# A change to a kernel

A Trainium2 kernel in raw Bass. Each change is traced through the code before it is run; then its result is given, and at the end why.

## The inputs

From the reference program:

~~~python
D_MODEL = 1024
BATCH = 1
SEQ = 1024
DEPTH = 1
HEAD_DIM = 64
N_HEADS_SB = 4
N_HEADS_DIL = 4
N_HEADS_FOX = 4
W_SB = N_HEADS_SB * HEAD_DIM
W_DIL = N_HEADS_DIL * HEAD_DIM
W_FOX = N_HEADS_FOX * HEAD_DIM
CONV_WIDTH = D_MODEL - W_SB - W_DIL - W_FOX
N_CONV_GROUPS = 4
CONV_K = 3
DIL_PATTERNS = ((128, 1), (512, 4), (2048, 16))
BLOCK_Q = 128
REL_BUCKETS = 32
REL_MAX_DIST = 2048
D_FF = ((8 * D_MODEL + 3 * 256 - 1) // (3 * 256)) * 256
PROJ_WIDTH = 3 * W_SB + 3 * W_DIL + 3 * W_FOX + 3 * CONV_WIDTH + N_HEADS_FOX
DN_ALPHA = (2 * DEPTH) ** 0.25
DN_BETA = (8 * DEPTH) ** -0.25
LN_EPS = 1e-5
kernel_name = "hybrid_parallel_sb_dilated_fox_shortconv"
_drawn_inputs = setup_inputs
def setup_inputs(seed: int = 0) -> dict:
    key = jax.random.key(seed)
    ks = jax.random.split(key, 13)
    f32 = jnp.float32
    nrm = lambda k, shape, s: jax.random.normal(k, shape, f32) * s
    return {
        "x": jax.random.normal(ks[0], (BATCH, SEQ, D_MODEL), f32),
        "w_in": nrm(ks[1], (DEPTH, D_MODEL, PROJ_WIDTH), D_MODEL ** -0.5),
        "f_bias": 1.0 + nrm(ks[2], (DEPTH, N_HEADS_FOX), 0.1),
        "conv_w": nrm(ks[3], (DEPTH, CONV_K, CONV_WIDTH), CONV_K ** -0.5),
        "w_out": nrm(ks[4], (DEPTH, D_MODEL, D_MODEL), D_MODEL ** -0.5 * DN_BETA),
        "rel_bias": nrm(ks[5], (REL_BUCKETS, N_HEADS_DIL), 0.1),
        "ln1_g": 1.0 + nrm(ks[6], (DEPTH, D_MODEL), 0.02),
        "ln1_b": nrm(ks[7], (DEPTH, D_MODEL), 0.02),
        "w_gate": nrm(ks[8], (DEPTH, D_MODEL, D_FF), D_MODEL ** -0.5),
        "w_up": nrm(ks[9], (DEPTH, D_MODEL, D_FF), D_MODEL ** -0.5),
        "w_down": nrm(ks[10], (DEPTH, D_FF, D_MODEL), D_FF ** -0.5 * DN_BETA),
        "ln2_g": 1.0 + nrm(ks[11], (DEPTH, D_MODEL), 0.02),
        "ln2_b": nrm(ks[12], (DEPTH, D_MODEL), 0.02),
    }
def setup_inputs(seed=0):
    import zlib
    import numpy as np
    out = dict(_drawn_inputs(seed))
    spreads = {}
    factors = {'f_bias': 53.888, 'rel_bias': 8.0, 'ln1_b': 2.751, 'ln2_g': 8.015, 'ln2_b': 8.174}
    for name, (base, spread) in spreads.items():
        noise = np.random.default_rng([zlib.crc32(name.encode()), seed]).standard_normal(out[name].shape)
        drawn = base * np.exp(spread * noise) if base else spread * noise
        out[name] = __import__('jax').numpy.asarray(drawn.astype(out[name].dtype))
    for name, factor in factors.items():
        out[name] = (out[name] * factor).astype(out[name].dtype)
    return out
~~~

## The kernel

This version passes the check below. Parts that the changes do not touch are left out, as marked.

~~~python
from contextlib import ExitStack
import concourse.bass as bass
import numpy as np
from concourse import mybir
F32 = mybir.dt.float32
F32R = mybir.dt.float32r
BF16 = mybir.dt.bfloat16
ACT = mybir.ActivationFunctionType
ALU = mybir.AluOpType
P = 128
S = 1024
D = 1024
KC = D // P
ST = S // P
HALF = 512
HD = 64
SCALE = HD ** -0.5
FF = 2816
FC = FF // P
GROUPS = FC // 2
PAIRED = (GROUPS - 3) // 2
GATES = 4
W_KIND = 3 * 256
CONV0 = 3 * W_KIND
GATE0 = CONV0 + 3 * 256
ALPHA = 2.0 ** 0.25
EPS = 1e-5
MASKED = 1e30
BUCKETS, MAX_DIST = 32, 2048
SB, DIL, FOX = 0, 1, 2
VW = 192
TAB = 1279
TOEP = 1152
def bucket_starts():
    d = np.arange(S)
    exact = BUCKETS // 2
    nf = np.maximum(d, 1).astype(np.float32)
    large = exact + (np.log(nf / np.float32(exact)) / np.float32(np.log(MAX_DIST / exact))
                     * np.float32(BUCKETS - exact)).astype(np.int32)
    b = np.where(d < exact, d, np.minimum(large, BUCKETS - 1))
    return [(int(k), int(np.argmax(b == k))) for k in range(BUCKETS) if (b == k).any()]
def layer(nc, x, w_in, f_bias, conv_w, w_out, rel_bias, ln1_g, ln1_b, w_gate, w_up, w_down,
          ln2_g, ln2_b, out):
    x, out = x[0], out[0]
    w_in, w_out, w_gate, w_up, w_down = w_in[0], w_out[0], w_gate[0], w_up[0], w_down[0]
    qk_scr = nc.dram_tensor("qk_scr", [6, 2, P, 2, S], F32, kind="Internal").ap()
    v_scr = nc.dram_tensor("v_scr", [6, P, 2, ST, VW], F32, kind="Internal").ap()
    tab_scr = nc.dram_tensor("tab_scr", [4, TAB], F32, kind="Internal").ap()
    cum_scr = nc.dram_tensor("cum_scr", [4, S], F32, kind="Internal").ap()
    X_Q = 2 * ST
    KIND_Q = 12
    PROJ_UNITS = 6 * 3
    CONV_ORDER = [("b", 0), ("c", 0), ("b", 1), ("h", 0), ("c", 1), ("h", 1), ("f", 0)]
    CONV_COL = {"b": CONV0, "c": CONV0 + 256, "h": CONV0 + 512}
    STEPS = [(pr, h, g) for pr in range(6) for h in range(2) for g in (0, 2, 1, 3)]
    NS = len(STEPS)
    CUM = [0]
    for _, _, g in STEPS:
        CUM.append(CUM[-1] + g + 1)
    QUANTA = [(s, j) for s in range(NS) for j in range(STEPS[s][2] + 1)]
    TILES = [(s, a) for s in range(2, NS) for a in range(2)]
    def on_dve(s, a):
        return kind(s) == SB and STEPS[s][2] >= 2 and a == 1
    def finished(s, a, dve):
        return sum(on_dve(r, b) == dve for r in range(s + 1) for b in range(2) if (r, b) <= (s, a))
    def start(s, a):
        return CUM[s - 2] + min(a, STEPS[s - 2][2])
    def kind(s):
        return STEPS[s][0] // 2
    def width(s):
        return (2 * STEPS[s][2] + 2) * P
    persistent, early, attn, late = ExitStack(), ExitStack(), ExitStack(), ExitStack()
    with persistent:
        def sb(stack, name, shape, dt=F32):
            return stack.enter_context(nc.sbuf_tensor(name, shape, dt))
        def sem(name):
            return persistent.enter_context(nc.semaphore(name))
        act_hi = sb(persistent, "act_hi", [P, KC, S], F32R)
        act_lo = sb(persistent, "act_lo", [P, KC, S], F32R)
        ident = sb(persistent, "ident", [P, P])
        ident_bf = sb(persistent, "ident_bf", [P, P], BF16)
        eps_t = sb(persistent, "eps_t", [P, 1])
        to_attn = ExitStack()
        q_st, kh_st, kl_st, v_t = [], [], [], []
        def stacks(stack, par):
            for lst, nm in ((q_st, "q_st"), (kh_st, "kh_st"), (kl_st, "kl_st")):
                lst.append([sb(stack, f"{nm}{par}{h}", [P, S], F32R) for h in range(2)])
            v_t.append(sb(stack, f"v_t{par}", [P, 2, ST, VW], F32R))
        stacks(to_attn, 0)
        conv_out = sb(to_attn, "conv_out", [P, 2, S])
        masks = sb(to_attn, "masks", [P, 2, 2, 256], BF16)
        raw = sb(early, "raw", [P, 3, D])
        w_hi = sb(early, "w_hi", [P, 3, D], F32R)
        w_lo = sb(early, "w_lo", [P, 3, D], F32R)
        stg = sb(early, "stg", [P, 4, 2, HALF], F32R)
        stg_v = sb(early, "stg_v", [P, 2, 2, 2, 2, VW], F32R)
        scratch = sb(early, "scratch", [P, 4, D])
        conv_u = sb(early, "conv_u", [P, S + 2])
        gate_f = sb(early, "gate_f", [GATES, S])
        gate_e = sb(early, "gate_e", [GATES, S])
        conv_wt = sb(early, "conv_wt", [P, 3, 2])
        rel_t = sb(early, "rel_t", [4, BUCKETS])
        fb_t = sb(early, "fb_t", [4, 1])
# ... lines 104 to 107 left out
        rest = [sb(attn, f"rest{n}", [P, 2, S]) for n in range(2)]
        pt_hi = sb(attn, "pt_hi", [P, 3, 2, 256], F32R)
        pt_lo = sb(attn, "pt_lo", [P, 3, 2, 256], F32R)
        bias_t = sb(attn, "bias_t", [P, 2, TOEP])
        negmax = sb(attn, "negmax", [P, 8])
        den = sb(attn, "den", [P, 8])
        rden = sb(attn, "rden", [P, 8])
# ... lines 115 to 130 left out
        psA = persistent.enter_context(nc.psum_tensor("psA", [P, 4, HALF], F32))
        psB = persistent.enter_context(nc.psum_tensor("psB", [P, 4, HALF], F32))
# ... lines 133 to 137 left out
        q_done, q_hi, q_lo = sem("q_done"), sem("q_hi"), sem("q_lo")
        stored_qk = [sem(f"stored_qk{i}") for i in range(4)]
        stored_v = [sem(f"stored_v{i}") for i in range(2)]
        gap_zeroed = sem("gap_zeroed")
        tab_ready, tab_stored = sem("tab_ready"), sem("tab_stored")
        conv_done, conv_act, conv_dve = sem("conv_done"), sem("conv_act"), sem("conv_dve")
        conv_ready = sem("conv_ready")
        gate_step = sem("gate_step")
        cum_ready, cum_stored = sem("cum_ready"), sem("cum_stored")
        qkv_loaded = [sem("qkv_loaded0"), sem("qkv_loaded1")]
        bias_loaded = [sem("bias_loaded0"), sem("bias_loaded1")]
        z_ready, z_read_act, z_read_dve = sem("z_ready"), sem("z_read_act"), sem("z_read_dve")
        exp_done, rden_ready, probs_ready = sem("exp_done"), sem("rden_ready"), sem("probs_ready")
        probs_ready_dve = sem("probs_ready_dve")
        rest_scanned = sem("rest_scanned")
        pt_ready, pt_hi_done, pt_lo_done = sem("pt_ready"), sem("pt_hi_done"), sem("pt_lo_done")
        pv_done, o_hi, o_lo = sem("pv_done"), sem("o_hi"), sem("o_lo")
        conv_split = sem("conv_split")
        raw3_loaded = [sem(f"raw3_loaded{i}") for i in range(3)]
        w3hi_ready, w3lo_ready = sem("w3hi_ready"), sem("w3lo_ready")
# ... lines 158 to 166 left out
        def in_unit(col):
            return w_in[:, col].rearrange("(k p) n -> p k n", p=P)
        def as_chunks(slot):
            return slot.rearrange("p (k n) -> p k n", k=KC)
        block = persistent.enter_context(nc.Block())
        @block.sync
        def _(sp):
# ... lines 174 to 180 left out
            QK_COL = [0, 256, 128, 384]
            def load_qk(col, slot):
                sp.dma_start(as_chunks(raw[:, slot, :]), in_unit(col)).then_inc(raw_loaded[slot], 16)
            def load_v(kind_i, half, slot):
                rows = w_in[half * HALF:(half + 1) * HALF, bass.ds(kind_i * W_KIND + 512, 256)]
                sp.dma_start(raw[:, slot, :].rearrange("p (k n) -> p k n", k=4),
                             rows.rearrange("(k p) n -> p k n", p=P)).then_inc(raw_loaded[slot], 16)
# ... lines 188 to 197 left out
            with sp.Fori(0, 3) as i:
                for c in range(6):
# ... lines 200 to 215 left out
                    elif c == 5:
                        for v in range(4):
                            sp.wait_ge(q_lo, 12 * i + (X_Q + 8 + v + 1))
                            for pr in range(2):
                                sp.dma_start(
                                    v_scr[bass.ds(2 * i + pr, 1), :, :, 2 * v:2 * v + 2, :]
                                    .rearrange("a p t s n -> (a p) t (s n)"),
                                    stg_v[:, v % 2, :, pr, :, :].rearrange("p t s n -> p t (s n)").bitcast(F32))\
                                  .then_inc(stored_v[v % 2], 16)
            for c in range(3, 7):
                u = PROJ_UNITS + c
# ... lines 227 to 242 left out
            def load_pair(pr):
                par = pr % 2
                for h in range(2):
                    for which, part, stride, dst in ((0, 0, S, q_st), (1, 0, 0, kh_st), (1, 1, 0, kl_st)):
                        at = ((pr * 2 + which) * P + h * HD) * 2 * S + part * S
                        sp.dma_start(dst[par][h][:, :].bitcast(F32),
                                     bass.AP(qk_scr.tensor, at, [[stride, 2], [2 * S, HD], [1, S]]))\
                          .then_inc(qkv_loaded[par], 16)
                sp.dma_start(v_t[par][:, :, :, :].bitcast(F32), v_scr[pr]).then_inc(qkv_loaded[par], 16)
            def load_bias(hd):
                if hd < 8:
                    src = bass.AP(tab_scr.tensor, (hd - 4) * TAB, [[1, P], [1, TOEP]])
                    dst = bias_t[:, hd % 2, :]
                else:
                    src = bass.AP(cum_scr.tensor, (hd - 8) * S, [[0, P], [1, S]])
                    dst = bias_t[:, hd % 2, 0:S]
                sp.dma_start(dst, src).then_inc(bias_loaded[hd % 2], 16)
            load_pair(0)
            sp.wait_ge(tab_stored, 16)
            sp.wait_ge(cum_ready, 1)
            sp.dma_start(cum_scr, gate_e[:, :]).then_inc(cum_stored, 16)
            sp.wait_ge(cum_stored, 16)
            sp.wait_ge(conv_ready, 4)
# ... lines 266 to 268 left out
            for pr in range(2, 6):
                sp.wait_ge(pv_done, CUM[8 * (pr - 1)])
                load_pair(pr)
                for hd in (2 * pr, 2 * pr + 1) if pr > 2 else ():
                    sp.wait_ge(z_read_dve, 8 * (hd - 2 - 4) + 8)
                    load_bias(hd)
            sp.wait_ge(pv_done, CUM[8 * 5])
            def slot_free(u):
                if isinstance(u, int) and u < 3:
                    return
                sp.wait_ge(w3hi_ready, u - 2)
                sp.wait_ge(w3lo_ready, u - 2)
# ... lines 281 to 295 left out
            def load_gu(u, slot, w, chunk):
                slot_free(u)
                sp.dma_start(as_chunks(raw3[:, slot, :]),
                             w[:, bass.ds(chunk * P, P)].rearrange("(k p) n -> p k n", p=P))\
                  .then_inc(raw3_loaded[slot], 16)
            def load_dn(u, slot, chunk):
                slot_free(u)
                sp.dma_start(raw3[:, slot, :], w_down[bass.ds(chunk * P, P), :])\
                  .then_inc(raw3_loaded[slot], 16)
# ... lines 305 to 307 left out
            def load_group(it, j):
                at = 12 + 6 * j
                load_gu(12 * it + at, at % 3, w_gate, 4 * it + (2 * j + 2))
                load_gu(12 * it + (at + 1), (at + 1) % 3, w_up, 4 * it + (2 * j + 2))
                load_dn(12 * it + (at + 2), (at + 2) % 3, 4 * it + 2 * j)
                load_dn(12 * it + (at + 3), (at + 3) % 3, 4 * it + (2 * j + 1))
                load_gu(12 * it + (at + 4), (at + 4) % 3, w_gate, 4 * it + (2 * j + 3))
                load_gu(12 * it + (at + 5), (at + 5) % 3, w_up, 4 * it + (2 * j + 3))
# ... lines 316 to 337 left out
        def _(pool):
            pool.memset(ident[:, :], 0.0).then_inc(consts_ready, 1)
            pool.wait_ge(consts_ready, 1)
            pool.affine_select(out=ident[:, :], in_=ident[:, :], compare_op=ALU.not_equal, fill=1.0,
                               base=0, pattern=[[-1, P]], channel_multiplier=1).then_inc(consts_ready, 1)
            pool.memset(stg_v[:, :, :, :, :, HD:P].rearrange("p s t r k n -> p (s t r k) n").bitcast(F32),
                        0.0).then_inc(gap_zeroed, 1)
            pool.memset(conv_u[:, 0:2], 0.0).then_inc(gap_zeroed, 1)
            pool.memset(eps_t[:, :], EPS).then_inc(gap_zeroed, 1)
            pool.wait_ge(consts_ready, 2)
            pool.tensor_copy(ident_bf[:, :], ident[:, :]).then_inc(consts_ready, 1)
            pool.memset(masks[:, :, :, :].rearrange("p a b n -> p (a b n)"), 0.0).then_inc(consts_ready, 1)
            pool.wait_ge(consts_ready, 4)
            for strict in range(2):
                for a in range(2):
# ... lines 353 to 356 left out
            def split_lo(u, slot, n_loaded):
                pool.wait_ge(raw_loaded[slot], n_loaded)
                pool.wait_ge(whi_ready, u + 1)
                pool.tensor_tensor(w_lo[:, slot, :], raw[:, slot, :], w_hi[:, slot, :].bitcast(F32),
                                   ALU.subtract).then_inc(wlo_ready, 1)
            with pool.Fori(0, 3) as i:
                for c in range(6):
# ... lines 364 to 367 left out
            for ch in range(2):
                pool.wait_ge(q_hi, X_Q + 3 * KIND_Q + ch + 1)
                pool.tensor_tensor(act_lo[:, 6 + ch, :], conv_out[:, ch, :],
                                   act_hi[:, 6 + ch, :].bitcast(F32), ALU.subtract).then_inc(conv_split, 1)
            def probabilities(s, a):
                t, W = 2 * s + a, width(s)
                p = probs[s % 3][:, a, 0:W]
                if kind(s) == SB:
                    pool.wait_ge(rest_scanned, t + 1)
                    pool.tensor_tensor(p[:, 0:W - 1], p[:, 0:W - 1], rest[s % 2][:, a, 1:W], ALU.mult)\
                        .then_inc(probs_ready, 1)
                else:
                    pool.wait_ge(rden_ready, t - 32 + 1)
                    pool.tensor_tensor(p, p, rden[:, t % 8:t % 8 + 1].broadcast_to([P, W]), ALU.mult)\
                        .then_inc(probs_ready, 1)
            def split3_lo(u, slot, n_loaded):
                pool.wait_ge(raw3_loaded[slot % 3], n_loaded)
                pool.wait_ge(w3hi_ready, u + 1)
                pool.tensor_tensor(w3_lo[:, slot, :], raw3[:, slot % 3, :], w3_hi[:, slot, :].bitcast(F32),
                                   ALU.subtract).then_inc(w3lo_ready, 1)
            for s in range(NS):
                for a in range(2):
                    if not on_dve(s, a):
                        probabilities(s, a)
            for u in range(12):
                split3_lo(u, u % 6, 16 * (u // 3 + 1))
            with pool.Fori(0, PAIRED) as it:
                for c in range(12):
# ... lines 396 to 399 left out
        def _(act):
            def split_hi(slot, n_loaded):
                act.wait_ge(raw_loaded[slot], n_loaded)
                act.activation(w_hi[:, slot, :], raw[:, slot, :], ACT.Copy).then_inc(whi_ready, 1)
            for Q in range(X_Q):
                st, h = divmod(Q, 2)
# ... lines 406 to 410 left out
                   .then_inc(q_hi, 1)
            for c in (1, 2):
                split_hi(c, 16)
            act.wait_ge(gap_zeroed, 1)
            with act.Fori(0, 3) as i:
                for c in range(6):
                    if c < 4:
                        for n in range(2):
                            Q = 2 * c + n
# ... lines 420 to 424 left out
                    elif c == 5:
                        for v in range(4):
                            act.wait_ge(q_done, 12 * i + (X_Q + 8 + v + 1))
                            if v >= 2:
                                act.wait_ge(stored_v[v % 2], 64 * i + 32)
                            for pr in range(2):
                                op = act.activation(
                                    stg_v[:, v % 2, 0, pr, :, :]
                                    .rearrange("p s (w n) -> p s w n", n=HD)[:, :, 0:3:2, :],
                                    psA[:, v, :].rearrange("p (s r w n) -> p s r w n", s=2, r=2, w=2)
                                    [:, :, pr, :, :], ACT.Copy)
                            op.then_inc(q_hi, 1)
# ... lines 437 to 443 left out
            for c, (what, ch) in enumerate(CONV_ORDER):
                for n in range(2):
# ... lines 446 to 455 left out
                    act.activation(conv_b[:, ch, cols] if what == "b" else conv_c[:, cols], bank,
                                   ACT.Copy).then_inc(conv_act, 1)
                if c + 3 < len(CONV_ORDER):
                    u = PROJ_UNITS + c + 3
# ... lines 460 to 462 left out
            def softmax_part(s, a):
                t, W = 2 * s + a, width(s)
                p = probs[s % 3][:, a, 0:W]
                if kind(s) == SB:
                    z = psA[:, 2 * a:2 * a + 2, :].rearrange("p b n -> p (b n)")[:, 0:W]
                    if s >= 3:
                        act.wait_ge(pt_ready, CUM[s - 2])
                    elif s == 2:
                        act.wait_ge(conv_split, 2)
                    act.wait_ge(z_ready, t + 1)
                    act.activation(p, z, ACT.Sigmoid, scale=-1.0)
                    if s >= 2:
                        if on_dve(s - 2, a):
                            act.wait_ge(probs_ready_dve, finished(s - 2, a, True))
                        else:
                            act.wait_ge(probs_ready, finished(s - 2, a, False))
                    act.activation(rest[s % 2][:, a, 0:W], z, ACT.Sigmoid).then_inc(z_read_act, 1)
                else:
                    act.wait_ge(z_read_dve, t - 32 + 1)
                    act.activation(p, p, ACT.Exp, bias=negmax[:, t % 8:t % 8 + 1], scale=-1.0,
                                   accum_out=den[:, t % 8:t % 8 + 1]).then_inc(exp_done, 1)
            def transposed_hi(s, j):
                k = CUM[s] + j
                act.wait_ge(pt_ready, k + 1)
                if k >= 3:
                    act.wait_ge(pv_done, k - 2)
                act.activation(pt_hi[:, k % 3, :, :].rearrange("p b n -> p (b n)"), psB[:, k % 2, :],
                               ACT.Copy).then_inc(pt_hi_done, 1)
            def mixed_hi(s):
                pr, h, g = STEPS[s]
                act.wait_ge(pv_done, CUM[s + 1])
                lanes = slice(h * HD, (h + 1) * HD)
                act.activation(act_hi[lanes, pr, g * 256:(g + 1) * 256], psB[lanes, 2 + s % 2, 0:256],
                               ACT.Copy).then_inc(o_hi, 1)
            def split3_hi(slot, n_loaded):
                act.wait_ge(raw3_loaded[slot % 3], n_loaded)
                act.activation(w3_hi[:, slot, :], raw3[:, slot % 3, :], ACT.Copy).then_inc(w3hi_ready, 1)
            for s in range(2):
                for a in range(2):
                    softmax_part(s, a)
                if s == 0:
                    for ch in range(2):
                        act.wait_ge(conv_ready, 2 * ch + 2)
                        act.activation(act_hi[:, 6 + ch, :], conv_out[:, ch, :], ACT.Copy)\
                           .then_inc(q_hi, 1)
            act.activation(gate_e[:, :], gate_f[:, :], ACT.Abs).then_inc(gate_step, 1)
            act.wait_ge(gate_step, 3)
            act.activation(gate_e[:, :], gate_e[:, :], ACT.Exp, scale=-1.0).then_inc(gate_step, 1)
            act.wait_ge(gate_step, 4)
            act.activation(gate_e[:, :], gate_e[:, :], ACT.Ln, bias=1.0).then_inc(gate_step, 1)
            for k, (s, j) in enumerate(QUANTA):
                transposed_hi(s, j)
                for r, a in TILES:
                    if start(r, a) + (0 if kind(r) == SB else 1) == k:
                        softmax_part(r, a)
                for r in range(NS):
                    if CUM[r + 1] + 1 == k:
                        mixed_hi(r)
                if CUM[NS - 2] <= k < CUM[NS - 2] + 3:
                    split3_hi(k - CUM[NS - 2], 16)
            mixed_hi(NS - 1)
            def split3(u):
                if u >= 6:
                    act.wait_ge(wo_done, ST if u < 10 else 2 * ST)
                split3_hi(u % 6, 16 * (u // 3 + 1))
            def ln_root(n, st):
                act.wait_ge(ln_stats, n + 1)
                act.activation(std[:, st % 2, 0:1], mv[:, st % 2, 1:2], ACT.Sqrt, bias=eps_t[:, 0:1])\
                   .then_inc(ln_std, 1)
            def x1_hi_part(st):
                for h in range(2):
                    q = 2 * st + h
                    act.wait_ge(x1_t, q + 1)
                    act.activation(act_hi[:, 4 * h:4 * h + 4, st * P:(st + 1) * P],
                                   psB[:, q % 4, :].rearrange("p (k n) -> p k n", k=4), ACT.Copy)\
                       .then_inc(x1_hi, 1)
                act.activation(y[:, st, :], y[:, st, :], ACT.Copy, scale=ALPHA).then_inc(x1_scaled, 1)
            for u in range(3, 10):
                split3(u)
# ... lines 542 to 546 left out
            for u in range(10, 14):
                split3(u)
            def gated_unit(n_gu, par, ch):
                for n in range(2):
                    act.wait_ge(gu_done, n_gu + n + 1)
                    act.activation(silu_t[:, n, :], psA[:, 2 * n, :], ACT.Silu).then_inc(silu_done, 1)
                for n in range(2):
                    act.wait_ge(h_done, n_gu + n + 1)
                    act.activation(h_hi[:, par, ch, n * HALF:(n + 1) * HALF], h_t[:, n, :], ACT.Copy)\
                       .then_inc(hhi_done, 1)
            gated_unit(0, 0, 0)
            gated_unit(2, 0, 1)
            def group(it, j):
                for m in range(3):
                    for c in range(2):
                        u = 12 + 6 * j + 2 * m + 2 + c
                        split3_hi(u % 6, 64 * it + 16 * (u // 3 + 1))
                    if m != 1:
                        gated_unit(8 * it + (4 + 4 * j + m), (j + 1) % 2, m // 2)
# ... lines 566 to 576 left out
        def _(dve):
            chained = [0]
            def chain(op):
                chained[0] += 1
                op.then_inc(dve_step, 1)
                dve.wait_ge(dve_step, chained[0])
            for Q in range(X_Q):
# ... lines 584 to 586 left out
                dve.tensor_tensor(act_lo[part], psA[:, Q % 4, :].rearrange("p (k n) -> p k n", k=4),
                                  act_hi[part].bitcast(F32), ALU.subtract).then_inc(q_lo, 1)
            tab = conv_out[0:4].rearrange("p a n -> p (a n)")[:, 0:TAB]
            base = conv_u[0:4, 2:2 + S]
# ... lines 591 to 602 left out
                chain(dve.tensor_scalar(tab[:, lo + TAB - S:hi + 1 + TAB - S:step], base[:, lo:hi + 1:step],
                                        -float(np.log(count)), None, ALU.add))
            dve.memset(base, 0.0).then_inc(tab_ready, 1)
            dve.wait_ge(gap_zeroed, 1)
            with dve.Fori(0, 3) as i:
                for c in range(4):
                    for n in range(2):
                        Q = 2 * c + n
# ... lines 611 to 619 left out
                for v in range(4):
                    dve.wait_ge(q_hi, 12 * i + (X_Q + 8 + v + 1))
                    for pr in range(2):
                        heads = [stg_v[:, v % 2, part, pr, :, :]
                                 .rearrange("p s (w n) -> p s w n", n=HD)[:, :, 0:3:2, :]
                                 for part in range(2)]
                        op = dve.tensor_tensor(
                            heads[1], psA[:, v, :].rearrange("p (s r w n) -> p s r w n", s=2, r=2, w=2)
                            [:, :, pr, :, :], heads[0].bitcast(F32), ALU.subtract)
                    op.then_inc(q_lo, 1)
            dve.wait_ge(tab_stored, 16)
            dve.wait_ge(gap_zeroed, 3)
            n_act = {("c", 0): 2, ("c", 1): 6}
            for c, (what, ch) in enumerate(CONV_ORDER):
                if what != "h":
# ... lines 635 to 652 left out
            def scores_min(s, a):
# ... lines 654 to 664 left out
                dve.wait_ge(z_ready, t + 1)
                dve.wait_ge(pt_ready, CUM[s - 2])
                if g == 0 and a == 0:
                    dve.wait_ge(bias_loaded[hd % 2], 16 * ((hd - 4) // 2 + 1))
# ... lines 669 to 672 left out
            def shares(s, a):
                t, W = 2 * s + a, width(s)
                if kind(s) == SB:
                    r = rest[s % 2][:, a, 0:W]
                    dve.wait_ge(z_read_act, t + 1)
                    dve.tensor_tensor_scan(r[:, ::-1], r[:, ::-1], r[:, ::-1], 1.0, ALU.mult, ALU.bypass)\
                       .then_inc(rest_scanned, 1)
                    if on_dve(s, a):
                        p = probs[s % 3][:, a, 0:W - 1]
                        dve.wait_ge(rest_scanned, t + 1)
                        dve.tensor_tensor(p, p, r[:, 1:W], ALU.mult).then_inc(probs_ready_dve, 1)
                else:
                    c = slice(t % 8, t % 8 + 1)
                    dve.wait_ge(exp_done, t - 32 + 1)
                    dve.reciprocal(rden[:, c], den[:, c]).then_inc(rden_ready, 1)
            def transposed_lo(s, j):
                k = CUM[s] + j
                dve.wait_ge(pt_hi_done, k + 1)
                dve.tensor_tensor(pt_lo[:, k % 3, :, :].rearrange("p b n -> p (b n)"), psB[:, k % 2, :],
                                  pt_hi[:, k % 3, :, :].rearrange("p b n -> p (b n)").bitcast(F32),
                                  ALU.subtract).then_inc(pt_lo_done, 1)
            def mixed_lo(s):
                pr, h, g = STEPS[s]
                dve.wait_ge(o_hi, s + 1)
                lanes = slice(h * HD, (h + 1) * HD)
                dve.tensor_tensor(act_lo[lanes, pr, g * 256:(g + 1) * 256], psB[lanes, 2 + s % 2, 0:256],
                                  act_hi[lanes, pr, g * 256:(g + 1) * 256].bitcast(F32), ALU.subtract)\
                   .then_inc(o_lo, 1)
            for s in range(2):
                for a in range(2):
                    shares(s, a)
# ... lines 704 to 708 left out
            for k, (s, j) in enumerate(QUANTA):
# ... lines 710 to 715 left out
                        shares(r, a)
                for r in range(NS):
                    if CUM[r + 1] + 1 == k:
                        mixed_lo(r)
            mixed_lo(NS - 1)
            ln_chained = [0]
            def ln_chain(op):
                ln_chained[0] += 1
                op.then_inc(ln_step, 1)
                dve.wait_ge(ln_step, ln_chained[0])
            def ln_moments(st):
                for n in range(2):
                    op = dve.bn_stats(stats[:, st % 2, n, :], y[:, st, n * HALF:(n + 1) * HALF])
                ln_chain(op)
                dve.bn_aggr(mv[:, st % 2, :], stats[:, st % 2, :, :]).then_inc(ln_stats, 1)
            def ln_finish(n, st, parts=1):
                dve.wait_ge(ln_std, n + 1)
                dve.wait_ge(ln_stats, n + 1)
                ln_chain(dve.reciprocal(std[:, st % 2, 1:2], std[:, st % 2, 0:1]))
                yt = y[:, st, :]
                ln_chain(dve.scalar_tensor_tensor(out=yt, in0=yt, scalar=mv[:, st % 2, 0:1],
                                                  in1=gb[:, 0, :], op0=ALU.subtract, op1=ALU.mult))
                for part in range(parts):
                    cols = slice(part * D // parts, (part + 1) * D // parts)
                    dve.scalar_tensor_tensor(out=yt[:, cols], in0=yt[:, cols], scalar=std[:, st % 2, 1:2],
                                             in1=gb[:, 1, cols], op0=ALU.mult, op1=ALU.add)\
                       .then_inc(ln_done, 1)
            def x1_lo_part(st):
                for h in range(2):
                    q = 2 * st + h
                    part = (slice(None), slice(4 * h, 4 * h + 4), slice(st * P, (st + 1) * P))
                    dve.wait_ge(x1_hi, q + 1)
                    dve.tensor_tensor(act_lo[part], psB[:, q % 4, :].rearrange("p (k n) -> p k n", k=4),
                                      act_hi[part].bitcast(F32), ALU.subtract).then_inc(psb_drained, 1)
# ... lines 750 to 768 left out
            def gated_unit(n_gu, par, ch):
                for n in range(2):
                    dve.wait_ge(silu_done, n_gu + n + 1)
                    if not (isinstance(n_gu, int) and n_gu == 0):
                        dve.wait_ge(hlo_done, n_gu + (n - 1))
                    dve.tensor_tensor(h_t[:, n, :], psA[:, 2 * n + 1, :], silu_t[:, n, :], ALU.mult)\
                       .then_inc(h_done, 1)
                for n in range(2):
                    cols = slice(n * HALF, (n + 1) * HALF)
                    dve.wait_ge(hhi_done, n_gu + n + 1)
                    dve.tensor_tensor(h_lo[:, par, ch, cols], h_t[:, n, :],
                                      h_hi[:, par, ch, cols].bitcast(F32), ALU.subtract).then_inc(hlo_done, 1)
            def add_down(n_dn, st, nh):
                q = 2 * st + nh
                dve.wait_ge(dn_done, n_dn + q + 1)
                yp = y[:, st, nh * HALF:(nh + 1) * HALF]
                dve.tensor_tensor(yp, yp, psB[:, q % 4, :], ALU.add).then_inc(psb_drained, 1)
# ... lines 786 to 788 left out
            def group(it, j):
                gated_unit(8 * it + (4 + 4 * j), (j + 1) % 2, 0)
                for q in range(16):
                    add_down(32 * it + 16 * j, q // 2, q % 2)
                gated_unit(8 * it + (4 + 4 * j + 2), (j + 1) % 2, 1)
# ... lines 794 to 812 left out
        def _(pe):
            def product(dst, w, v, first, last):
                pe.matmul(dst, w[0], v[0], start=first, stop=False)
                pe.matmul(dst, w[0], v[1], start=False, stop=False)
                return pe.matmul(dst, w[1], v[0], start=False, stop=last)
            def act_cols(k, cols):
                return act_hi[:, k, cols], act_lo[:, k, cols]
# ... lines 820 to 831 left out
            def unit_w(slot):
                return [as_chunks(w[:, slot, :]) for w in (w_hi, w_lo)]
            def feature_major(dst, slot, n):
                w = unit_w(slot)
                for k in range(KC):
                    op = product(dst, (w[0][:, k, :], w[1][:, k, :]),
                                 act_cols(k, slice(n * HALF, (n + 1) * HALF)), k == 0, k == KC - 1)
                return op
            pe.wait_ge(q_lo, X_Q)
            with pe.Fori(0, 3) as i:
                for c in range(4):
                    pe.wait_ge(wlo_ready, 6 * i + (c + 1))
                    for n in range(2):
                        Q = 2 * c + n
# ... lines 846 to 898 left out
            def transposes(s, j):
# ... lines 900 to 905 left out
                for a in range(2):
                    if j == 0:
                        if on_dve(s, a):
                            pe.wait_ge(probs_ready_dve, finished(s, a, True))
                        else:
                            pe.wait_ge(probs_ready, finished(s, a, False))
                    for b in range(2):
                        kb = 2 * j + b
# ... lines 914 to 916 left out
            def values(s, j):
                pr, h, g = STEPS[s]
                k = CUM[s] + j
                if j == 0 and s >= 2:
                    pe.wait_ge(o_lo, s - 1)
                pe.wait_ge(pt_lo_done, k + 1)
                for b in range(2):
                    v = [v_t[pr % 2][:, part, 2 * j + b, h * HD:h * HD + P] for part in range(2)]
                    op = product(psB[:, 2 + s % 2, 0:256], v, (pt_hi[:, k % 3, b, :], pt_lo[:, k % 3, b, :]),
                                 j == 0 and b == 0, j == g and b == 1)
                op.then_inc(pv_done, 1)
            for s in range(2):
                for a in range(2):
# ... lines 930 to 939 left out
            pe.wait_ge(conv_split, 2)
            pe.wait_ge(o_lo, NS)
            pe.wait_ge(z_read_dve, 64)
            def x1_transposes(st):
                pe.wait_ge(ln_done, st + 1)
                for h in range(2):
                    q = 2 * st + h
                    if q >= 4:
                        pe.wait_ge(psb_drained, q - 3)
                    for k in range(4):
                        c = 4 * h + k
                        op = pe.transpose(psB[:, q % 4, k * P:(k + 1) * P], y[:, st, c * P:(c + 1) * P],
                                          ident[:, :])
                    op.then_inc(x1_t, 1)
# ... lines 954 to 969 left out
            def gated_part(slot, n, m):
                w = [as_chunks(t[:, slot + m, :]) for t in (w3_hi, w3_lo)]
                for k in range(KC):
                    op = product(psA[:, 2 * n + m, :], (w[0][:, k, :], w[1][:, k, :]),
                                 act_cols(k, slice(n * HALF, (n + 1) * HALF)), k == 0, k == KC - 1)
                return op
            def gate_up(u, slot, n_gu, halves=range(2)):
                pe.wait_ge(w3lo_ready, u + 2)
                for n in halves:
                    if not (isinstance(n_gu, int) and n_gu == 0):
                        pe.wait_ge(h_done, n_gu + (n - 1))
                    gated_part(slot, n, 0)
                    gated_part(slot, n, 1).then_inc(gu_done, 1)
            def down(u, slot, n_dn, par, n_h):
                pe.wait_ge(w3lo_ready, u + 2)
                pe.wait_ge(hlo_done, n_h)
                for q in range(16):
                    st, nh = divmod(q, 2)
                    pe.wait_ge(psb_drained, n_dn + (X_Q + q - 3))
                    for ch in range(2):
                        w = [t[:, slot + ch, nh * HALF:(nh + 1) * HALF] for t in (w3_hi, w3_lo)]
                        cols = slice(st * P, (st + 1) * P)
                        op = product(psB[:, q % 4, :], (h_hi[:, par, ch, cols], h_lo[:, par, ch, cols]), w,
                                     ch == 0, ch == 1)
                    op.then_inc(dn_done, 1)
# ... lines 995 to 1004 left out
            def group(it, j):
                at = 12 + 6 * j
                gate_up(12 * it + at, 0, 8 * it + (4 + 4 * j))
                down(12 * it + (at + 2), 2, 32 * it + 16 * j, j % 2, 8 * it + (4 + 4 * j))
                gate_up(12 * it + (at + 4), 4, 8 * it + (4 + 4 * j + 2))
# ... lines 1010 to 1015 left out
            def last_down(q, ch):
                st, nh = divmod(q, 2)
                slot, par, c = (4, 5, 0, 1)[ch], 1 - ch // 2, ch % 2
                w = [t[:, slot, nh * HALF:(nh + 1) * HALF] for t in (w3_hi, w3_lo)]
                cols = slice(st * P, (st + 1) * P)
                return product(psB[:, q % 4, :], (h_hi[:, par, c, cols], h_lo[:, par, c, cols]), w,
                               ch == 0, ch == 3)
# ... lines 1023 to 1038 left out
_NAMES = ["x", "w_in", "f_bias", "conv_w", "w_out", "rel_bias", "ln1_g", "ln1_b", "w_gate", "w_up",
          "w_down", "ln2_g", "ln2_b"]
def kernel(**inputs):
# ... lines 1042 to 1047 left out
    for name in _NAMES:
        a = _np.ascontiguousarray(inputs[name])
        arrays[f"in_{name}"] = a
        args.append(nc.dram_tensor(f"in_{name}", a.shape, _mybir.dt.from_np(a.dtype),
                                   kind="ExternalInput").ap())
    args.append(nc.dram_tensor("out_x", (1, S, D), F32, kind="ExternalOutput").ap())
# ... lines 1054 to 1057 left out
~~~

## The check

Each version is built for the chip and then run in the instruction-level simulator with its race detector on. The run must end, and the outputs must be finite and agree with the reference within bounds. A version can fail by a data race, a semaphore race, a deadlock, NaN or inf, wrong values, a read of memory that it has not written, or a refusal by the build. The simulator fills memory that was never written with NaN and refuses most reads of bytes that still belong to an earlier tile.

## Change 1, to the kernel above

~~~diff
--- before.py
+++ after.py
@@ -28,7 +28,7 @@
 MASKED = 1e30
 BUCKETS, MAX_DIST = 32, 2048
 SB, DIL, FOX = 0, 1, 2
-VW = 192
+VW = 4 * HD
 TAB = 1279
 TOEP = 1152
 def bucket_starts():
@@ -44,7 +44,7 @@
     x, out = x[0], out[0]
     w_in, w_out, w_gate, w_up, w_down = w_in[0], w_out[0], w_gate[0], w_up[0], w_down[0]
     qk_scr = nc.dram_tensor("qk_scr", [6, 2, P, 2, S], F32, kind="Internal").ap()
-    v_scr = nc.dram_tensor("v_scr", [6, P, 2, ST, VW], F32, kind="Internal").ap()
+    v_scr = nc.dram_tensor("v_scr", [6, P, ST, VW], F32, kind="Internal").ap()
     tab_scr = nc.dram_tensor("tab_scr", [4, TAB], F32, kind="Internal").ap()
     cum_scr = nc.dram_tensor("cum_scr", [4, S], F32, kind="Internal").ap()
     X_Q = 2 * ST
@@ -85,19 +85,19 @@
         def stacks(stack, par):
             for lst, nm in ((q_st, "q_st"), (kh_st, "kh_st"), (kl_st, "kl_st")):
                 lst.append([sb(stack, f"{nm}{par}{h}", [P, S], F32R) for h in range(2)])
-            v_t.append(sb(stack, f"v_t{par}", [P, 2, ST, VW], F32R))
+            v_t.append(sb(stack, f"v_t{par}", [P, ST, VW], F32R))
         stacks(to_attn, 0)
+        gate_f = sb(to_attn, "gate_f", [GATES, S])
+        gate_e = sb(to_attn, "gate_e", [GATES, S])
         conv_out = sb(to_attn, "conv_out", [P, 2, S])
         masks = sb(to_attn, "masks", [P, 2, 2, 256], BF16)
         raw = sb(early, "raw", [P, 3, D])
         w_hi = sb(early, "w_hi", [P, 3, D], F32R)
         w_lo = sb(early, "w_lo", [P, 3, D], F32R)
         stg = sb(early, "stg", [P, 4, 2, HALF], F32R)
-        stg_v = sb(early, "stg_v", [P, 2, 2, 2, 2, VW], F32R)
+        stg_v = sb(early, "stg_v", [P, 2, 2, 2, VW], F32R)
         scratch = sb(early, "scratch", [P, 4, D])
         conv_u = sb(early, "conv_u", [P, S + 2])
-        gate_f = sb(early, "gate_f", [GATES, S])
-        gate_e = sb(early, "gate_e", [GATES, S])
         conv_wt = sb(early, "conv_wt", [P, 3, 2])
         rel_t = sb(early, "rel_t", [4, BUCKETS])
         fb_t = sb(early, "fb_t", [4, 1])
@@ -108,6 +108,7 @@
         rest = [sb(attn, f"rest{n}", [P, 2, S]) for n in range(2)]
         pt_hi = sb(attn, "pt_hi", [P, 3, 2, 256], F32R)
         pt_lo = sb(attn, "pt_lo", [P, 3, 2, 256], F32R)
+        o_sum = sb(attn, "o_sum", [P, 3, 256])
         bias_t = sb(attn, "bias_t", [P, 2, TOEP])
         negmax = sb(attn, "negmax", [P, 8])
         den = sb(attn, "den", [P, 8])
@@ -138,7 +139,7 @@
         q_done, q_hi, q_lo = sem("q_done"), sem("q_hi"), sem("q_lo")
         stored_qk = [sem(f"stored_qk{i}") for i in range(4)]
         stored_v = [sem(f"stored_v{i}") for i in range(2)]
-        gap_zeroed = sem("gap_zeroed")
+        pads_ready = sem("pads_ready")
         tab_ready, tab_stored = sem("tab_ready"), sem("tab_stored")
         conv_done, conv_act, conv_dve = sem("conv_done"), sem("conv_act"), sem("conv_dve")
         conv_ready = sem("conv_ready")
@@ -151,7 +152,8 @@
         probs_ready_dve = sem("probs_ready_dve")
         rest_scanned = sem("rest_scanned")
         pt_ready, pt_hi_done, pt_lo_done = sem("pt_ready"), sem("pt_hi_done"), sem("pt_lo_done")
-        pv_done, o_hi, o_lo = sem("pv_done"), sem("o_hi"), sem("o_lo")
+        pv_done, o_moved, o_added = sem("pv_done"), sem("o_moved"), sem("o_added")
+        o_hi, o_lo = sem("o_hi"), sem("o_lo")
         conv_split = sem("conv_split")
         raw3_loaded = [sem(f"raw3_loaded{i}") for i in range(3)]
         w3hi_ready, w3lo_ready = sem("w3hi_ready"), sem("w3lo_ready")
@@ -218,9 +220,9 @@
                             sp.wait_ge(q_lo, 12 * i + (X_Q + 8 + v + 1))
                             for pr in range(2):
                                 sp.dma_start(
-                                    v_scr[bass.ds(2 * i + pr, 1), :, :, 2 * v:2 * v + 2, :]
-                                    .rearrange("a p t s n -> (a p) t (s n)"),
-                                    stg_v[:, v % 2, :, pr, :, :].rearrange("p t s n -> p t (s n)").bitcast(F32))\
+                                    v_scr[bass.ds(2 * i + pr, 1), :, 2 * v:2 * v + 2, :]
+                                    .rearrange("a p s n -> (a p) (s n)"),
+                                    stg_v[:, v % 2, pr, :, :].rearrange("p s n -> p (s n)").bitcast(F32))\
                                   .then_inc(stored_v[v % 2], 16)
             for c in range(3, 7):
                 u = PROJ_UNITS + c
@@ -248,7 +250,7 @@
                         sp.dma_start(dst[par][h][:, :].bitcast(F32),
                                      bass.AP(qk_scr.tensor, at, [[stride, 2], [2 * S, HD], [1, S]]))\
                           .then_inc(qkv_loaded[par], 16)
-                sp.dma_start(v_t[par][:, :, :, :].bitcast(F32), v_scr[pr]).then_inc(qkv_loaded[par], 16)
+                sp.dma_start(v_t[par][:, :, :].bitcast(F32), v_scr[pr]).then_inc(qkv_loaded[par], 16)
             def load_bias(hd):
                 if hd < 8:
                     src = bass.AP(tab_scr.tensor, (hd - 4) * TAB, [[1, P], [1, TOEP]])
@@ -340,10 +342,8 @@
             pool.wait_ge(consts_ready, 1)
             pool.affine_select(out=ident[:, :], in_=ident[:, :], compare_op=ALU.not_equal, fill=1.0,
                                base=0, pattern=[[-1, P]], channel_multiplier=1).then_inc(consts_ready, 1)
-            pool.memset(stg_v[:, :, :, :, :, HD:P].rearrange("p s t r k n -> p (s t r k) n").bitcast(F32),
-                        0.0).then_inc(gap_zeroed, 1)
-            pool.memset(conv_u[:, 0:2], 0.0).then_inc(gap_zeroed, 1)
-            pool.memset(eps_t[:, :], EPS).then_inc(gap_zeroed, 1)
+            pool.memset(conv_u[:, 0:2], 0.0).then_inc(pads_ready, 1)
+            pool.memset(eps_t[:, :], EPS).then_inc(pads_ready, 1)
             pool.wait_ge(consts_ready, 2)
             pool.tensor_copy(ident_bf[:, :], ident[:, :]).then_inc(consts_ready, 1)
             pool.memset(masks[:, :, :, :].rearrange("p a b n -> p (a b n)"), 0.0).then_inc(consts_ready, 1)
@@ -380,6 +380,14 @@
                     pool.wait_ge(rden_ready, t - 32 + 1)
                     pool.tensor_tensor(p, p, rden[:, t % 8:t % 8 + 1].broadcast_to([P, W]), ALU.mult)\
                         .then_inc(probs_ready, 1)
+            def mixed_lo(s):
+                pr, h, g = STEPS[s]
+                pool.wait_ge(o_hi, s + 1)
+                lanes = slice(h * HD, (h + 1) * HD)
+                pool.tensor_tensor(act_lo[lanes, pr, g * 256:(g + 1) * 256], o_sum[lanes, s % 3, :],
+                                   act_hi[lanes, pr, g * 256:(g + 1) * 256].bitcast(F32), ALU.subtract)\
+                    .then_inc(o_lo, 1)
+                pool.wait_ge(o_lo, s + 1)
             def split3_lo(u, slot, n_loaded):
                 pool.wait_ge(raw3_loaded[slot % 3], n_loaded)
                 pool.wait_ge(w3hi_ready, u + 1)
@@ -389,6 +397,12 @@
                 for a in range(2):
                     if not on_dve(s, a):
                         probabilities(s, a)
+                if s >= 3:
+                    pool.wait_ge(probs_ready, finished(s, 1, False))
+                    mixed_lo(s - 3)
+            pool.wait_ge(probs_ready, finished(NS - 1, 1, False))
+            for s in range(NS - 3, NS):
+                mixed_lo(s)
             for u in range(12):
                 split3_lo(u, u % 6, 16 * (u // 3 + 1))
             with pool.Fori(0, PAIRED) as it:
@@ -411,7 +425,6 @@
                    .then_inc(q_hi, 1)
             for c in (1, 2):
                 split_hi(c, 16)
-            act.wait_ge(gap_zeroed, 1)
             with act.Fori(0, 3) as i:
                 for c in range(6):
                     if c < 4:
@@ -429,8 +442,8 @@
                                 act.wait_ge(stored_v[v % 2], 64 * i + 32)
                             for pr in range(2):
                                 op = act.activation(
-                                    stg_v[:, v % 2, 0, pr, :, :]
-                                    .rearrange("p s (w n) -> p s w n", n=HD)[:, :, 0:3:2, :],
+                                    stg_v[:, v % 2, pr, :, :]
+                                    .rearrange("p s (w n) -> p s w n", n=HD)[:, :, 0:4:3, :],
                                     psA[:, v, :].rearrange("p (s r w n) -> p s r w n", s=2, r=2, w=2)
                                     [:, :, pr, :, :], ACT.Copy)
                             op.then_inc(q_hi, 1)
@@ -488,12 +501,19 @@
                     act.wait_ge(pv_done, k - 2)
                 act.activation(pt_hi[:, k % 3, :, :].rearrange("p b n -> p (b n)"), psB[:, k % 2, :],
                                ACT.Copy).then_inc(pt_hi_done, 1)
+            def mixed_move(s):
+                _, h, _ = STEPS[s]
+                act.wait_ge(pv_done, CUM[s + 1])
+                if s >= 3:
+                    act.wait_ge(o_lo, s - 2)
+                act.activation(o_sum[h * HD:(h + 1) * HD, s % 3, :],
+                               psB[(1 - h) * HD:(2 - h) * HD, 2 + s % 2, 0:256], ACT.Copy).then_inc(o_moved, 1)
             def mixed_hi(s):
                 pr, h, g = STEPS[s]
-                act.wait_ge(pv_done, CUM[s + 1])
+                act.wait_ge(o_added, s + 1)
                 lanes = slice(h * HD, (h + 1) * HD)
-                act.activation(act_hi[lanes, pr, g * 256:(g + 1) * 256], psB[lanes, 2 + s % 2, 0:256],
-                               ACT.Copy).then_inc(o_hi, 1)
+                act.activation(act_hi[lanes, pr, g * 256:(g + 1) * 256], o_sum[lanes, s % 3, :], ACT.Copy)\
+                   .then_inc(o_hi, 1)
             def split3_hi(slot, n_loaded):
                 act.wait_ge(raw3_loaded[slot % 3], n_loaded)
                 act.activation(w3_hi[:, slot, :], raw3[:, slot % 3, :], ACT.Copy).then_inc(w3hi_ready, 1)
@@ -516,10 +536,13 @@
                     if start(r, a) + (0 if kind(r) == SB else 1) == k:
                         softmax_part(r, a)
                 for r in range(NS):
+                    if CUM[r + 1] + 2 == k:
+                        mixed_hi(r)
                     if CUM[r + 1] + 1 == k:
-                        mixed_hi(r)
+                        mixed_move(r)
                 if CUM[NS - 2] <= k < CUM[NS - 2] + 3:
                     split3_hi(k - CUM[NS - 2], 16)
+            mixed_move(NS - 1)
             mixed_hi(NS - 1)
             def split3(u):
                 if u >= 6:
@@ -603,7 +626,6 @@
                 chain(dve.tensor_scalar(tab[:, lo + TAB - S:hi + 1 + TAB - S:step], base[:, lo:hi + 1:step],
                                         -float(np.log(count)), None, ALU.add))
             dve.memset(base, 0.0).then_inc(tab_ready, 1)
-            dve.wait_ge(gap_zeroed, 1)
             with dve.Fori(0, 3) as i:
                 for c in range(4):
                     for n in range(2):
@@ -620,15 +642,13 @@
                 for v in range(4):
                     dve.wait_ge(q_hi, 12 * i + (X_Q + 8 + v + 1))
                     for pr in range(2):
-                        heads = [stg_v[:, v % 2, part, pr, :, :]
-                                 .rearrange("p s (w n) -> p s w n", n=HD)[:, :, 0:3:2, :]
-                                 for part in range(2)]
+                        parts = stg_v[:, v % 2, pr, :, :].rearrange("p s (w n) -> p s w n", n=HD)
                         op = dve.tensor_tensor(
-                            heads[1], psA[:, v, :].rearrange("p (s r w n) -> p s r w n", s=2, r=2, w=2)
-                            [:, :, pr, :, :], heads[0].bitcast(F32), ALU.subtract)
+                            parts[:, :, 1:3, :], psA[:, v, :].rearrange("p (s r w n) -> p s r w n", s=2, r=2, w=2)
+                            [:, :, pr, :, :], parts[:, :, 0:4:3, :].bitcast(F32), ALU.subtract)
                     op.then_inc(q_lo, 1)
             dve.wait_ge(tab_stored, 16)
-            dve.wait_ge(gap_zeroed, 3)
+            dve.wait_ge(pads_ready, 2)
             n_act = {("c", 0): 2, ("c", 1): 6}
             for c, (what, ch) in enumerate(CONV_ORDER):
                 if what != "h":
@@ -691,13 +711,11 @@
                 dve.tensor_tensor(pt_lo[:, k % 3, :, :].rearrange("p b n -> p (b n)"), psB[:, k % 2, :],
                                   pt_hi[:, k % 3, :, :].rearrange("p b n -> p (b n)").bitcast(F32),
                                   ALU.subtract).then_inc(pt_lo_done, 1)
-            def mixed_lo(s):
-                pr, h, g = STEPS[s]
-                dve.wait_ge(o_hi, s + 1)
-                lanes = slice(h * HD, (h + 1) * HD)
-                dve.tensor_tensor(act_lo[lanes, pr, g * 256:(g + 1) * 256], psB[lanes, 2 + s % 2, 0:256],
-                                  act_hi[lanes, pr, g * 256:(g + 1) * 256].bitcast(F32), ALU.subtract)\
-                   .then_inc(o_lo, 1)
+            def mixed_add(s):
+                lanes = slice(STEPS[s][1] * HD, (STEPS[s][1] + 1) * HD)
+                dve.wait_ge(o_moved, s + 1)
+                dve.tensor_tensor(o_sum[lanes, s % 3, :], o_sum[lanes, s % 3, :], psB[lanes, 2 + s % 2, 0:256], ALU.add)\
+                   .then_inc(o_added, 1)
             for s in range(2):
                 for a in range(2):
                     shares(s, a)
@@ -716,8 +734,8 @@
                         shares(r, a)
                 for r in range(NS):
                     if CUM[r + 1] + 1 == k:
-                        mixed_lo(r)
-            mixed_lo(NS - 1)
+                        mixed_add(r)
+            mixed_add(NS - 1)
             ln_chained = [0]
             def ln_chain(op):
                 ln_chained[0] += 1
@@ -918,12 +936,13 @@
                 pr, h, g = STEPS[s]
                 k = CUM[s] + j
                 if j == 0 and s >= 2:
-                    pe.wait_ge(o_lo, s - 1)
+                    pe.wait_ge(o_added, s - 1)
                 pe.wait_ge(pt_lo_done, k + 1)
                 for b in range(2):
-                    v = [v_t[pr % 2][:, part, 2 * j + b, h * HD:h * HD + P] for part in range(2)]
-                    op = product(psB[:, 2 + s % 2, 0:256], v, (pt_hi[:, k % 3, b, :], pt_lo[:, k % 3, b, :]),
-                                 j == 0 and b == 0, j == g and b == 1)
+                    v = v_t[pr % 2][:, 2 * j + b, h * P:(h + 1) * P]
+                    o = psB[:, 2 + s % 2, 0:256]
+                    pe.matmul(o, v, pt_hi[:, k % 3, b, :], start=j == 0 and b == 0, stop=False)
+                    op = pe.matmul(o, v, pt_lo[:, k % 3, b, :], start=False, stop=j == g and b == 1)
                 op.then_inc(pv_done, 1)
             for s in range(2):
                 for a in range(2):
~~~

### Trace

1. Hunks in order.
 - `VW` 192 to 256; `v_scr` loses its part dimension.
 - `v_t` becomes [P, ST, VW]; `gate_f` and `gate_e` move from `early` to `to_attn`; `stg_v` becomes [P,2,2,2,VW].
 - New `o_sum` [P,3,256] in `attn`.
 - `gap_zeroed` becomes `pads_ready`; new `o_moved` and `o_added`.
 - SP's v store and v load take the new shapes.
 - Pool loses the gap memset and gains `mixed_lo`.
 - ACT: v split into columns 0:4:3; new `mixed_move`; `mixed_hi` reads `o_sum`.
 - DVE: low parts into columns 1:3; `mixed_add` replaces `mixed_lo`.
 - PE: `values` issues two matmuls per block over `h * P:(h + 1) * P` and waits on `o_added`.

2. Column order of v. ACT writes 64-wide groups 0 and 3 from w=0 and w=1, giving hi of head 0 and hi of head 1. DVE writes groups 1 and 2, giving lo of head 0 and lo of head 1. All 256 columns are written, so no gap needs zeroing. Head 0 takes columns 0:128 = [hi|lo]; head 1 takes 128:256 = [lo|hi]. The DMA rows match: 2 × 256 elements on both sides.

3. Arithmetic. For h=0, PSUM partitions 0..63 hold hi·(pt_hi+pt_lo) and 64..127 hold lo·(pt_hi+pt_lo). `mixed_move` copies `psB[(1 - h) * HD:(2 - h) * HD, ...]`, that is 64..127, into `o_sum[0:64]`, and `mixed_add` adds 0..63. For h=1 the move takes 0..63 into 64..127. The sum is the old product plus lo·lo. The first matmul starts the group with `j == 0 and b == 0` on all four quadrants and the last stops it. Values agree.

4. Operands. `mixed_move` is ACT reading PSUM at partition 64 and writing SBUF at 0, both quadrant starts; the Trainium skill models an input's and an output's start quadrant separately for VectorE and does not say for ACT that they must match. `mixed_add` has one PSUM input. Pool's `mixed_lo` touches SBUF only, as GpSimd must.

5. Does any engine read `o_sum` or the PSUM bank out of order? Move(s) waits `pv_done`; add(s) waits `o_moved >= s+1`; hi(s) waits `o_added >= s+1`; Pool's low part waits `o_hi >= s+1`. Reuse of slot s%3: move(3) waits `o_lo >= 1`, which is mixed_lo(0), itself behind hi(0). Move(47) waits `o_lo >= 45`, mixed_lo(44). The PSUM bank is rewritten by values(s) after `o_added >= s-1`, and add(s-2) follows move(s-2), so both readers are done. These orders hold.

6. Trips of ACT's loop. CUM runs 0,1,4,6,10. Move(0) comes at k=2, hi(0) at k=3; move(46) at CUM[47]+1 and hi(46) at CUM[47]+2, inside the last step's four quanta. Move(47) and hi(47) follow the loop. Where step r+1 has one quantum, hi(r) and move(r+1) share a k, in a harmless order.

7. Can Pool's new waits close a cycle? After probabilities(s), Pool waits for hi(s-3), at k = CUM[s-2]+2. That quantum lies in step s-2 or s-1, whose probabilities are already issued. At s=3 it is k=3, in step 1. ACT tiles started by then reach at most step s+1, and those wait on probabilities of s-1 at the latest. Move(r)'s wait on mixed_lo(r-3) is ahead of probabilities(r+1) in Pool's order. No cycle appears in the printed code; part of `scores`, `transposes` and `kernel` is left out and is not judged.

8. Removed waits. ACT and DVE lose `gap_zeroed >= 1`, whose only purpose was the deleted memset. The old count of 3 becomes `pads_ready >= 2`, covering `conv_u` and `eps_t`.

9. The tail. PE still waits `o_lo >= 48`, now raised by Pool, and each low part is behind its `o_hi`. Pool's `split3_lo` follows mixed_lo(47); ACT reaches hi(47) before `split3(3)`. This passes.

10. Why do the gates move? `o_sum` written at k=2 would not be ordered behind the DMA `sp.dma_start(cum_scr, gate_e[:, :])` if it overlaid `gate_e`. In `to_attn` the gates keep bytes of their own through attention, so that overlay is gone. The cost is 8 KiB held throughout.

11. Space, then, in bytes per partition, since growth meets a nearly full memory. Persistent: `act_hi` and `act_lo` 65,536, `ident` 512, `ident_bf` 256, `eps_t` 4: 66,308. `to_attn` after the change: six q/k stacks 24,576, `v_t0` 8,192, gates 8,192, `conv_out` 8,192, `masks` 2,048: 51,200. It was 24,576 + 12,288 + 8,192 + 2,048 = 47,104.

12. `attn`: lines 104 to 107 are left out, yet use fixes most of their content. `load_pair` indexes `v_t[par]` and `q_st[par]` for par 1, so a second set of stacks exists: 24,576 + 8,192. `probs[s % 3][:, a, 0:W]` needs three slots of [P,2,1024], since W reaches 1,024 and every residue meets g=3; in fp32 that is 24,576. Then `rest` 16,384, `pt_hi` and `pt_lo` 12,288, `o_sum` 3,072, `bias_t` 9,216, three small tiles 96. Sum: 98,400. Before: 99,424, with 12,288 for `v_t1` and no `o_sum`.

13. Totals while attention is live. Before: 66,308 + 47,104 + 99,424 = 212,836. After: 66,308 + 51,200 + 98,400 = 215,908. The Trainium skill's SBUF page gives 224 KiB active less 16 KiB of DMA scratch, about 208 KiB = 212,992. The old layout fits with 156 bytes to spare; the new one is 2,916 over.

14. Could the sum be too high? The two stacks of q/k/v must be live together, as pair pr+2 is loaded while pair pr+1 is used. `probs` in a narrower dtype would free room, but `pt_lo` splits fp32 values out of it, and the hi/lo scheme would be pointless on bf16. By the sums of step 12 `early` is smaller than `attn`, so its shrinkage by 12 KiB does not lower that peak. Net change at the peak is +8,192 for the gates, −8,192 for two `v_t`, +3,072 for `o_sum`. The one unseen element is the `probs` line itself.

15. Weighing. Data flow, waits and reuse close in steps 2 to 10. The space sum does not: +3,072 against 156 spare bytes, met at build, before anything runs. It rests on an inferred `probs` size and on the approximate 208 KiB. The forecast is that the build will refuse the kernel for lack of SBUF; should there be more room than summed, the version should pass.

Verdict before the run: the build refuses it (chance of passing: 35 in 100).

### Result

The version passed the check.

## Why change 1 passed

A near version failed with a data race:

~~~text
RaceCondition: Single-core race (core 0)
WRITE(act_hi) without proper synchronization with prior op READ(act_hi) which is Pool instruction #180, but this WRITE is only synchronized with Pool instructions through #177.
Prior Instruction I-1023 :  PL TensorTensor wait:S[o_hi]>=47 out=[dt.float32r@act_lo_set+529664:[[8192, 64], [1, 256]]] in=[dt.float32@o_sum_set+49408:[[768, 64], [1, 256]], dt.float32@act_hi_set+529664:[[8192, 64], [1, 256]]] op=AluOpType.subtract  update:S[o_lo]++1
[cut]
~~~

From that version to this one:

~~~diff
--- before.py
+++ after.py
@@ -543,5 +543,4 @@
                 if CUM[NS - 2] <= k < CUM[NS - 2] + 3:
                     split3_hi(k - CUM[NS - 2], 16)
-            mixed_hi(NS - 2)
             mixed_move(NS - 1)
             mixed_hi(NS - 1)
~~~

The easiest place to break is the drain of the last two steps. The loop issues `mixed_hi(r)` where `CUM[r + 1] + 2 == k`. `STEPS[47]` has g=3, so its quanta run from `CUM[47]` to `CUM[47]+3`, and `mixed_hi(46)` is already issued in the loop. Only step 47 remains, and `mixed_move(NS - 1)` and `mixed_hi(NS - 1)` drain it.

The near version adds `mixed_hi(NS - 2)`, a second write of the same `act_hi` tile. Its only wait, `o_added >= 47`, is already met and does not cover Pool's `mixed_lo(46)`. The message names Pool's read with `S[o_hi]>=47`, which is `mixed_lo(46)`. Its offsets agree: `o_sum` 49408 = 64·768 + 256 (slot 46%3 = 1), and `act_hi` 529664 = 64·8192 + 5·1024 + 256 (pr 5, g 1). The cut message does not print the writing instruction, but the one differing line makes it the duplicate. Synchronization through #177 likely comes from the chain behind Pool's last probabilities.

The rule comes from the message: a write must be ordered behind the earlier read. With one `mixed_hi` per step, `o_hi` rises once before each low part and `act_hi` is not rewritten under Pool. The duplicate would also let `o_hi >= 48` be met before `mixed_hi(47)`; not run.

On a chip. No chip run of this version is shown, and a pass in the simulator leaves that open.

The trace in hindsight. Steps 12 to 14 went wrong, and 15 leaned on them; step 11 adds the printed declarations correctly. Step 13 says "the new one is 2,916 over" by taking "about 208 KiB" as exactly 212,992 bytes and `probs`, whose declaration is not printed, as three fp32 tiles. The additions recount correctly, 212,836 and 215,908, but the premises were unproved, and both this version and the near one were built. Either the sum is too high or the limit is higher; the run does not say which. Step 14 called the `probs` line "the one unseen element", which is false: lines 115 to 130 are left out too, and `raw3` and `w3_hi`, which are already written in the last steps of attention, are in neither total. It still let 156 supposed spare bytes decide. A total that cannot be formed from the printed lines could not support a refusal; the printed growth was only +3,072.

Step 6 did visit the deciding place and closed it rightly: `mixed_hi(46)` falls "inside the last step's four quanta". It did not say that a second issue after the loop would race with Pool. Steps 5 and 7 recount correctly. Step 10's motive for moving the gates is conjecture; no run tested it.

To carry over. When a pipelined step is split into stages issued at different offsets of one loop, work out which last stages the loop already issues and check that the tail drains each remaining stage exactly once. An inferred space total against an approximate limit should not outweigh synchronization that closes.
